# A change to a kernel

A Trainium2 kernel in raw Bass. Each change is traced through the code before it is run; then its result is given, and at the end why.

## The inputs

From the reference program:

~~~python
D_MODEL = 1024
BATCH = 1
SEQ = 256
DEPTH = 2
HEAD_DIM = 64
N_MIXERS = 4
GROUP_HEADS = D_MODEL // HEAD_DIM // N_MIXERS
GROUP_WIDTH = GROUP_HEADS * HEAD_DIM
MIX_WIDTH = N_MIXERS * GROUP_WIDTH
MLA_Q_RANK = 256
MLA_KV_RANK = 128
MLA_NOPE = 64
MLA_ROPE = 32
MLA_V = HEAD_DIM
DIL_CONFIGS = ((128, 1), (512, 4), (2048, 16))
DIFF_QK = HEAD_DIM // 2
DIFF_V = HEAD_DIM
D_FF_DENSE = 2816
N_EXPERTS = 8
TOP_K = 2
D_FF_EXPERT = 3584
N_DENSE = (DEPTH + 1) // 2
N_MOE = DEPTH // 2
ROPE_THETA = 10000.0
NORM_EPS = 1e-6
BLOCK = 128
NEG_INF = -1e30
IN_SIZES = (MLA_Q_RANK, MLA_KV_RANK, MLA_ROPE,
            GROUP_WIDTH, GROUP_WIDTH, GROUP_WIDTH,
            GROUP_WIDTH, GROUP_WIDTH, GROUP_WIDTH, GROUP_HEADS,
            GROUP_WIDTH, GROUP_WIDTH, GROUP_WIDTH)
IN_WIDTH = 2724
kernel_name = 'hybrid_parallel_group_decoder'
_drawn_inputs = setup_inputs
def setup_inputs(seed: int = 0) -> dict:
    key = jax.random.key(seed)
    ks = jax.random.split(key, 24)
    gain = lambda k, shape: 1.0 + _normal(k, shape, 0.01)
    return {
        'x': _normal(ks[0], (BATCH, SEQ, D_MODEL), 1.0),
        'g_mix': gain(ks[1], (DEPTH, D_MODEL)),
        'w_in': _normal(ks[2], (DEPTH, D_MODEL, IN_WIDTH), D_MODEL ** -0.5),
        'b_forget': _normal(ks[3], (DEPTH, GROUP_HEADS), 0.1),
        'g_q_lat': gain(ks[4], (DEPTH, MLA_Q_RANK)),
        'g_kv_lat': gain(ks[5], (DEPTH, MLA_KV_RANK)),
        'w_uq': _normal(ks[6], (DEPTH, MLA_Q_RANK, GROUP_HEADS * (MLA_NOPE + MLA_ROPE)), MLA_Q_RANK ** -0.5),
        'w_ukv': _normal(ks[7], (DEPTH, MLA_KV_RANK, GROUP_HEADS * (MLA_NOPE + MLA_V)), MLA_KV_RANK ** -0.5),
        'lambda_q1': _normal(ks[8], (DEPTH, DIFF_QK), 0.1),
        'lambda_k1': _normal(ks[9], (DEPTH, DIFF_QK), 0.1),
        'lambda_q2': _normal(ks[10], (DEPTH, DIFF_QK), 0.1),
        'lambda_k2': _normal(ks[11], (DEPTH, DIFF_QK), 0.1),
        'g_diff_sub': gain(ks[12], (DEPTH, DIFF_V)),
        'w_out': _normal(ks[13], (DEPTH, MIX_WIDTH, D_MODEL), MIX_WIDTH ** -0.5),
        'g_ffn': gain(ks[14], (DEPTH, D_MODEL)),
        'w_ffn_gate': _normal(ks[15], (N_DENSE, D_MODEL, D_FF_DENSE), D_MODEL ** -0.5),
        'w_ffn_up': _normal(ks[16], (N_DENSE, D_MODEL, D_FF_DENSE), D_MODEL ** -0.5),
        'w_ffn_down': _normal(ks[17], (N_DENSE, D_FF_DENSE, D_MODEL), D_FF_DENSE ** -0.5),
        'w_router': _normal(ks[18], (N_MOE, D_MODEL, N_EXPERTS), D_MODEL ** -0.5),
        'w_exp_gate': _normal(ks[19], (N_MOE, N_EXPERTS, D_MODEL, D_FF_EXPERT), D_MODEL ** -0.5),
        'w_exp_up': _normal(ks[20], (N_MOE, N_EXPERTS, D_MODEL, D_FF_EXPERT), D_MODEL ** -0.5),
        'w_exp_down': _normal(ks[21], (N_MOE, N_EXPERTS, D_FF_EXPERT, D_MODEL), D_FF_EXPERT ** -0.5),
        'g_final': gain(ks[22], (D_MODEL,)),
    }
def setup_inputs(seed=0):
    import zlib
    import numpy as np
    out = dict(_drawn_inputs(seed))
    spreads = {}
    factors = {'g_mix': 3.965,
     'g_q_lat': 8.0,
     'g_kv_lat': 8.0,
     'g_diff_sub': 16.034,
     'g_final': 31.929,
     'g_ffn': 5.279}
    for name, (base, spread) in spreads.items():
        noise = np.random.default_rng([zlib.crc32(name.encode()), seed]).standard_normal(out[name].shape)
        drawn = base * np.exp(spread * noise) if base else spread * noise
        out[name] = jnp.asarray(drawn.astype(out[name].dtype))
    for name, factor in factors.items():
        out[name] = (out[name] * factor).astype(out[name].dtype)
    return out
~~~

## The kernel

This version passes the check below. Parts that the changes do not touch are left out, as marked.

~~~python
import math
from contextlib import ExitStack
import concourse.bass as bass
import numpy as np
from concourse import mybir
F32 = mybir.dt.float32
F32R = mybir.dt.float32r
I32 = mybir.dt.int32
U32 = mybir.dt.uint32
ALU = mybir.AluOpType
ACT = mybir.ActivationFunctionType
AX = mybir.AxisListType
P = 128
D_MODEL, SEQ, DEPTH = 1024, 256, 2
TILES = SEQ // P
KC = D_MODEL // P
HEADS, HEAD_DIM = 4, 64
# ... lines 18 to 22 left out
D_FF, D_FF_EXPERT, EXPERTS = 2816, 3584, 8
# ... lines 24 to 32 left out
NZ = len(Z_COLS)
RING = 7
SLOT = 4096
FW = 512
FF_STEPS = -(-D_FF // FW)
EX_STEPS = D_FF_EXPERT // FW
EX_CHUNKS = 3 * EX_STEPS
# ... lines 40 to 100 left out
def _constants():
    p = np.arange(P)[:, None]
    d1 = P + p - np.arange(SEQ)[None, :]
    count = sum(((d1 >= 0) & (d1 % dil == 0) & (d1 <= win)).astype(int) for win, dil in DIL_CONFIGS)
    parts = [
# ... lines 106 to 114 left out
        ("empty", np.stack([0 * p, SEQ + p, 0 * p], axis=2).repeat(EXPERTS, axis=1).reshape(P, 3 * EXPERTS)),
    ]
    for half in (16, 32):
        inv = np.float32(10000.0) ** (-np.arange(half, dtype=np.float32) / np.float32(half))
        for t in range(TILES):
            ang = (np.arange(P, dtype=np.float32)[:, None] + P * t) * inv[None, :].astype(np.float32)
            parts += [(f"cos{half}_{t}", np.cos(ang)), (f"sin{half}_{t}", np.sin(ang)),
                      (f"nsin{half}_{t}", -np.sin(ang))]
    at = 0
    for name, a in parts:
        CONST[name] = (at, a.shape[1])
        at += a.shape[1]
    return np.ascontiguousarray(np.concatenate([a for _, a in parts], axis=1).astype(np.float32))
CONSTANTS = _constants()
ALL = slice(None)
def plan_chunks(w):
# ... lines 131 to 133 left out
    for l in range(DEPTH):
        for c in range(NZ):
# ... lines 136 to 139 left out
            if c == 2:
                chunks.append([(0, (KC, b - a + HEADS), slice(0, b - a), rows(w["w_in"][l][:, a:b])),
                               (0, (KC, b - a + HEADS), slice(b - a, None),
                                rows(w["w_in"][l][:, FCOL:FCOL + HEADS]))])
            else:
                chunks.append([(0, (KC, b - a), ALL, rows(w["w_in"][l][:, a:b]))])
        for h in range(2):
            chunks.append([(0, (KC, FW), ALL, rows(w["w_out"][l][:, h * FW:(h + 1) * FW]))])
        if l == 0:
            for kind, s in ff_order(FF_STEPS):
                a, b = s * FW, min((s + 1) * FW, D_FF)
                if kind == "d":
                    chunks.append([(0, ((b - a) // P, D_MODEL), ALL, rows(w["w_ffn_down"][0][a:b, :]))])
                else:
                    src = w["w_ffn_gate"] if kind == "g" else w["w_ffn_up"]
                    chunks.append([(0, (KC, b - a), ALL, rows(src[0][:, a:b]))])
    return chunks
def tasks(steps):
    order = ff_order(steps)
    out = {}
    for j in range(steps):
        at = order.index(("u", j))
        for what, n in (("silu", at), ("act", at + 1), ("parts", at + 2)):
            out.setdefault(min(n, len(order) - 1), []).append((what, j))
    return out
def ff_order(steps):
    out = []
    for s in range(steps):
        out += [("g", s), ("u", s)]
        if s:
            out.append(("d", s - 1))
    return out + [("d", steps - 1)]
UNITS = 4
EX_UNITS = 4 * EX_CHUNKS
assert EX_UNITS % UNITS == 0
# ... lines 175 to 179 left out
FF_AT = L_CHUNKS
L1_AT = L_CHUNKS + 3 * FF_STEPS
# ... lines 182 to 185 left out
EX_POS = {c: i for i, c in enumerate(ff_order(EX_STEPS))}
FF_POS = {c: FF_AT + i for i, c in enumerate(ff_order(FF_STEPS))}
HT_BASE = {0: 0, 2: 4, 3: 8}
def tile_half(n, b):
    return divmod(b, 2) if n % 2 else (b % 2, b // 2)
MIXER_CHUNKS = ["Z0", "Z1", "LM", "Z2", "Z3", "Z4", "Z5", "W0", "W1"]
def mixer_chunk(l, name):
# ... lines 193 to 201 stand in the diff
M1_SLOTS = (1, 2, 3, 0)
def slot_plan():
    ff = [FF_SLOTS[k % RING] for k in range(2 * RING)] + [4, 5, 6, 4]
    assert len(ff) == L1_AT - FF_AT
    return [m % RING_A for m in range(L_CHUNKS)] + ff + [M1_SLOTS[m % RING_A] for m in range(L_CHUNKS)]
SLOT_OF = slot_plan()
def chunk_slot(n):
    return SLOT_OF[n] if n < EX_AT else EX_SLOTS[(n - EX_AT) % RING]
def units_through(n):
    if FF_AT <= n < L1_AT:
        kind, s = ff_order(FF_STEPS)[n - FF_AT]
        return FF_UNIT[(kind, s)] + ff_quarters(s)
# ... lines 214 to 217 left out
def build(nc, w, out):
# ... lines 219 to 232 left out
    with ExitStack() as ctx:
        def sb(name, shape, dt=F32):
            return ctx.enter_context(nc.sbuf_tensor(name, shape, dt))
        def sem(name):
            return ctx.enter_context(nc.semaphore(name))
        ps = ctx.enter_context(nc.psum_tensor("ps", [P, 8, 512], F32))
# ... lines 239 to 242 left out
        split = sb("split", [P, UNITS, 2, 1024], F32R)
        hTs = sb("hTs", [P, 2, KC, SEQ], F32R)
        x = sb("x", [P, TILES, D_MODEL])
        hn = sb("hn", [P, TILES, D_MODEL])
        y = hn
        hT = sb("hT", [P, KC, SEQ])
        yTs = hTs
# ... lines 250 to 258 left out
        w_r = sb("w_r", [P, KC, EXPERTS])
# ... lines 260 to 288 left out
        wideT = mx("wideT", [P, 2, HEADS, SEQ])
        pairT = mx("pairT", [P, 2, 2, SEQ])
        E = mx("E", [P, 2, 1024])
        pT = mx("pT", [P, 2, 8, P])
        qA = z[:, :, 0:HEADS * QK_A]
        latn = E[:, :, :].rearrange("p a b -> p (a b)")[:, 0:TILES * 384].rearrange("p (t n) -> p t n", t=TILES)
        latT = pT[:, :, :, :].rearrange("p a b c -> p (a b c)")[:, 0:3 * SEQ].rearrange("p (c n) -> p c n", c=3)
        mixer_mem.close()
# ... lines 297 to 302 stand in the diff
        slots = sb("slots", [P, 2, TILES, EXPERTS])
        slot_f = sb("slot_f", [P, 2, TILES])
        slot_i = sb("slot_i", [P, 2, TILES], U32)
        facts = sb("facts", [P, 2, TILES, 3], U32)
        sel = sb("sel", [P, TILES, SLOTS])
        back_id = sb("back_id", [P, 1 + TILES])
        xgTs = [hTs[:, :, :, :].rearrange("p i c n -> p (i c n)")[:, b * 2 * KC * SLOTS:(b + 1) * 2 * KC * SLOTS].rearrange(
            "p (i c n) -> p i c n", i=2, c=KC) for b in range(2)]
        ex_actTs = [acts[:, :, b * FW:(b + 1) * FW].rearrange("p i (q n) -> p i q n", q=4) for b in range(2)]
        ex_act = [ff_act[:, b * FW:(b + 1) * FW] for b in range(2)]
        xg = hn[:, 0, :]
        ex_out = hn[:, 1, :]
        hn_d = nc.dram_tensor("hn_rows", (SEQ, D_MODEL), F32).ap()
        xy_d = nc.dram_tensor("xy_rows", (SEQ + P, D_MODEL), F32).ap()
# ... lines 317 to 370 left out
        hi_done = sem("hi_done")
        lo_done = sem("lo_done")
        unit_done = sem("unit_done")
        hTh_done = sem("hTh_done")
        hTl_done = sem("hTl_done")
        ff_sd = sem("ff_silu")
        ff_ad = sem("ff_act")
# ... lines 378 to 383 stand in the diff
        empty_done, empty_out = sem("empty_done"), sem("empty_out")
        hn_out, xy_out, xy_again = sem("hn_out"), sem("xy_out"), sem("xy_again")
        sel_done = sem("sel_done")
        slots_done = sem("slots_done")
        slots_out = sem("slots_out")
        meta_in = sem("meta_in")
        xg_in = sem("xg_in")
# ... lines 391 to 406 left out
        def gains(n):
            a = GAIN_AT["g_ffn" if n % 2 else "g_mix"] + (n // 2) * KC
            return g_cols[:, a:a + KC]
# ... lines 410 to 414 left out
        def mixer_part(l, j):
# ... lines 416 to 422 left out
            return n, ks, wid, slot_view(n, 0, (KC, wid))[:, ks[0]:ks[0] + 2, :]
# ... lines 424 to 430 left out
        def ex_unit(u, cols=1024):
            return split[:, u % UNITS, 0, 0:cols], split[:, u % UNITS, 1, 0:cols]
        def as_block(ap, n):
            return ap.rearrange("p (a b) -> p a b", a=n)
        def ff_parts(kind, s):
            n, nq = FF_POS[(kind, s)], ff_quarters(s)
            if kind == "d":
                w_c = slot_view(n, 0, (nq, D_MODEL))
                return [(FF_UNIT[(kind, s)] + q, w_c[:, q:q + 1, :]) for q in range(nq)]
            w_c = slot_view(n, 0, (KC, nq * P))
            return [(FF_UNIT[(kind, s)] + q, w_c[:, :, q * P:(q + 1) * P]) for q in range(nq)]
# ... lines 442 to 453 left out
        def _(sp):
# ... lines 455 to 475 left out
            for name in ("g_mix", "g_ffn"):
                a = GAIN_AT[name]
                first.append((g_rows[a:a + DEPTH * KC, :], w[name].rearrange("l (c p) -> (l c) p", p=P)))
# ... lines 479 to 485 left out
            for dst, src in first:
                sp.dma_start(dst, src).then_inc(first_in, 16)
# ... lines 488 to 499 left out
            for dst, src in small:
                sp.dma_start(dst, src).then_inc(small_in, 16)
# ... lines 502 to 507 left out
            def expert_chunk(i, e, c):
# ... lines 509 to 512 left out
                kind, s = ff_order(EX_STEPS)[c % EX_CHUNKS]
                if kind == "d":
                    dst = slot_view(n, 0, (4, D_MODEL))
                    src = down_w[:, bass.ds(e * FQ + 4 * s, 4), :]
                else:
                    dst = slot_view(n, 0, (KC, FW))
                    src = (gate_w if kind == "g" else up_w)[:, bass.ds(e * KC, KC), s * FW:(s + 1) * FW]
                sp.dma_start(dst, src).then_inc(slot_in[chunk_slot(n)], 16)
# ... lines 521 to 528 left out
            def store(r):
                for t in range(TILES):
                    sp.wait_ge(out_ready, r * TILES + t + 1)
                    sp.dma_start(out[0].rearrange("(t p) d -> p t d", p=P)[:, t, :], hn[:, t, :]).then_inc(stored, 16)
# ... lines 533 to 545 left out
        def _(pool):
# ... lines 547 to 551 left out
            def rsqrt_mean(dst, src, n, width, signal):
                link(pool.tensor_scalar(dst, src, 1.0 / n, EPS, ALU.mult, ALU.add))
                pool.tensor_tensor(dst, dst, half_neg[:, 0:width], ALU.pow).then_inc(signal, 1)
# ... lines 555 to 558 left out
            def rope_b_tile(l, t):
# ... lines 560 to 567 left out
                pool.tensor_tensor(v, a, b, ALU.add).then_inc(rope_b[l], 1)
            def mixer(l):
# ... lines 570 to 583 left out
                for t in range(TILES):
                    pool.wait_ge(z_done[l], 2 * 4 + t + 1)
                    q = z[:, t, QCOL:QCOL + GROUP].rearrange("p (h d) -> p h d", h=HEADS)
                    pool.tensor_scalar(qC[:, t, :, 0:HEAD_DIM], q, HEAD_DIM ** -0.5, None,
                                       ALU.mult).then_inc(augq_done[l], 1)
            def token_rows():
                for t in range(TILES):
                    pool.wait_ge(hn_done, TILES + t + 1)
                    pool.dma_start(hn_d[t * P:(t + 1) * P, :], hn[:, t, :]).then_inc(hn_out, 16)
# ... lines 593 to 610 left out
            def scatter(i):
                r, e = divmod(i, EXPERTS)
                pool.wait_ge(eo_done, 2 * (i + 1))
                pool.indirect_dma_start(xy_d, bass.IndirectOffsetOnAxis(ap=meta[:, r, e, 1:2], axis=0),
                                        ex_out, None, compute_op=ALU.add).then_inc(scattered, 16)
# ... lines 616 to 661 left out
        def _(act):
# ... lines 663 to 667 left out
            def squares(n, t):
                act.activation(hn[:, t, :], x[:, t, :], ACT.Square, accum_out=sumsq[:, n, t:t + 1]).then_inc(sq_done, 1)
            def norm(n):
# ... lines 671 to 675 left out
                if n == 1:
                    for b in range(4):
                        act.wait_ge(hT_ps, 4 * n + b + 1)
                        high(n, b, ps[:, 2 + b % 2, :].rearrange("p (c n) -> p c n", c=4))
                    dense_chunk("g", 0, 2, 4)
                else:
                    act.dma_start(xy_d[SEQ:SEQ + P, :], x[:, 0, :]).then_inc(xy_out, 16)
                    expert_chunk(0, 0, 2, 4)
            def mixer_high(l, j):
# ... lines 685 to 690 left out
                if v >= UNITS:
                    act.wait_ge(unit_done, v + 1 - UNITS)
                act.activation(as_block(ex_unit(v, 2 * wid)[0], 2), src, ACT.Copy).then_inc(hi_done, 1)
            def mixer(l):
                def z_chunk(c, t):
# ... lines 696 to 698 left out
                    else:
                        act.wait_ge(unit_done, mixer_unit(l, 4 * c + 3) + 1)
# ... lines 701 to 703 left out
                    if c == 2:
                        act.activation(z[:, t, FCOL:FCOL + HEADS], ps[:, t, b - a:b - a + HEADS], ACT.Copy, scale=rms)
                    if c == NZ - 1:
                        act.activation(kC[:, t, :, 0:HEAD_DIM], as_block(ps[:, t, 0:GROUP], HEADS), ACT.Copy,
# ... lines 708 to 710 left out
                    act.activation(z[:, t, a:b], ps[:, t, a - first:b - first], ACT.Copy,
# ... lines 712 to 720 left out
                def pt_copy(k, b):
                    act.wait_ge(pt_ps[l], pt_done(k) - pt_batches(k) + b + 1)
                    act.activation(pT[:, k % 2, 4 * b:4 * b + 4, :],
                                   ps[:, 7, :].rearrange("p (b n) -> p b n", b=4),
                                   ACT.Copy).then_inc(pt_ev[l], 1)
                def y_high(n):
# ... lines 727 to 732 left out
                    if step == "YB":
                        act.activation(yTs[:, 0, 2:4, :], bank.rearrange("p (c n) -> p c n", c=2),
                                       ACT.Copy).then_inc(yh_done[l], 1)
                    elif step == "Y0":
                        act.activation(yTs[:, 0, 6:8, tok], src[:, 0:2], ACT.Copy, scale=g_sub[:, l:l + 1])
                        act.activation(yTs[:, 0, 0:2, tok], src[:, 2:4], ACT.Copy).then_inc(yh_done[l], 1)
                    else:
                        act.activation(yTs[:, 0, 4:6, tok], src, ACT.Copy).then_inc(yh_done[l], 1)
                def latent_products(step, t):
                    if step == "LMq":
                        act.wait_ge(lm_ps[l], 2 * t + 1)
                        act.activation(qA[:, t, :], ps[:, LM_BANK[t], 0:HEADS * QK_A], ACT.Copy).then_inc(uq_done[l], 1)
                    else:
                        act.wait_ge(lm_ps[l], 2 * t + 2)
                        kv = ps[:, LM_BANK[t] + 1, :].rearrange("p (h d) -> p h d", h=HEADS)
                        act.activation(kA[:, t, :, 0:NOPE], kv[:, :, 0:NOPE], ACT.Copy)
                        act.activation(vA[:, t, :].rearrange("p (h d) -> p h d", h=HEADS),
                                       kv[:, :, NOPE:], ACT.Copy).then_inc(ukv_done[l], 1)
# ... lines 751 to 782 left out
                        expert_chunk(0, 0, at[0], at[0] + 1)
            def dense_chunk(kind, s, first=0, last=4):
                n = FF_POS[(kind, s)]
                if first == 0:
                    act.wait_ge(slot_in[chunk_slot(n)], landed[n])
                for v, src in ff_parts(kind, s)[first:last]:
                    if v >= UNITS:
# ... lines 790 to 795 stand in the diff
                                i * EX_LAND + (landed_ex[c % EX_CHUNKS] + (c // EX_CHUNKS) * EX_LAND))
                for u in range(first, last):
                    v = EX_BASE + 4 * c + u
                    act.wait_ge(unit_done, i * EX_UNITS + (v + 1 - UNITS))
                    act.activation(ex_unit(v)[0], ex_part(c, u), ACT.Copy).then_inc(hi_done, 1)
            def high(n, b, src):
                t, half = tile_half(n, b)
                act.activation(hTs[:, 0, 4 * half:4 * half + 4, t * P:(t + 1) * P], src, ACT.Copy).then_inc(hTh_done, 1)
            def high_hT(n, b):
                t, half = tile_half(n, b)
                act.wait_ge(hT_done, HT_BASE[n] + b + 1)
                high(n, b, hT[:, 4 * half:4 * half + 4, t * P:(t + 1) * P])
            def dense_ff():
                after = tasks(FF_STEPS)
                for n, (kind, s) in enumerate(ff_order(FF_STEPS)):
                    if n:
                        dense_chunk(kind, s)
# ... lines 813 to 823 stand in the diff
                                act.wait_ge(unit_done, FF_UNIT[("d", j - 1)] + ff_quarters(j - 1))
                            act.activation(acts[:, 0, 0:nq * SEQ], ff_act[:, 0:nq * SEQ], ACT.Copy).then_inc(ff_ah, 1)
            def silu(n):
                i, j = divmod(n, EX_STEPS)
                act.wait_ge(unit_done, i * EX_UNITS + EX_BASE + 4 * EX_POS[("g", j)] + 4)
                if n >= 2:
                    act.wait_ge(actT_ps, n - 1)
                act.activation(ex_act[n % 2], ps[:, 0, :], ACT.Silu).then_inc(silu_done, 1)
            def act_high(n):
                act.wait_ge(actT_ps, n + 1)
                act.activation(ex_actTs[n % 2][:, 0], ps[:, 4 + n % 2, :].rearrange("p (q n) -> p q n", q=4),
                               ACT.Copy).then_inc(acth_done, 1)
            def token_high(i):
                act.wait_ge(xg_ps, i + 1)
                act.activation(xgTs[i % 2][:, 0], xg_bank(), ACT.Copy).then_inc(xgh_done, 1)
            def put_out(i, h):
                if h == 0:
                    act.wait_ge(unit_done, (i + 1) * EX_UNITS + EX_BASE)
# ... lines 842 to 846 left out
                act.activation(ex_out[:, xcols(h)], ps[:, 2 + h, :], ACT.Copy, scale=gate_of(i)).then_inc(eo_done, 1)
            def expert_items(first):
                after = tasks(EX_STEPS)
                last = first + EXPERTS - 1
                for i in range(first, last + 1):
                    for c in range(1, EX_CHUNKS):
# ... lines 853 to 862 left out
                        for what, j in after.get(c, ()):
                            if what == "silu":
                                silu(i * EX_STEPS + j)
                            elif what == "parts" and j < EX_STEPS - 1:
# ... lines 867 to 893 left out
            count = act.value_load(most_i[0:1, 0:1], min_val=0, max_val=SEQ)
# ... lines 895 to 901 left out
        def _(dve):
# ... lines 903 to 907 left out
            def turned(n, b):
# ... lines 909 to 911 left out
                dve.tensor_tensor(hT[:, 4 * half:4 * half + 4, t * P:(t + 1) * P],
                                  ps[:, 2 + b % 2, :].rearrange("p (c n) -> p c n", c=4), g,
                                  ALU.mult).then_inc(hT_done, 1)
            def token_rows(n, t):
                dve.wait_ge(grow_in, 16 if n == 1 else 32)
                dve.wait_ge(rstd_done, TILES * n + t + 1)
                dve.scalar_tensor_tensor(hn[:, t, :], x[:, t, :], rstd[:, n, t:t + 1], g_row[:, :],
                                         ALU.mult, ALU.mult).then_inc(hn_done, 1)
            def norm_ff():
                token_rows(1, 0)
                token_rows(1, 1)
                for b in range(4):
# ... lines 924 to 926 left out
                    low(hTs[:, 1, at[0], at[1]], ps[:, 2 + b % 2, :].rearrange("p (c n) -> p c n", c=4),
                        hTs[:, 0, at[0], at[1]], hTl_done)
# ... lines 929 to 931 left out
            def mixer_low(l, j):
                v = mixer_unit(l, j)
                _, _, wid, src = mixer_part(l, j)
                high, lo = ex_unit(v, 2 * wid)
                dve.wait_ge(hi_done, v + 1)
                low(as_block(lo, 2), src, as_block(high, 2), lo_done)
# ... lines 938 to 948 left out
            def mixer(l):
# ... lines 950 to 952 left out
                def latents():
# ... lines 954 to 968 left out
                    for t in range(TILES):
                        dve.tensor_scalar(latn[:, t, 0:Q_RANK], z[:, t, CQ:CQ + Q_RANK],
                                          lat_r[:, t, 0:1], None, ALU.mult)
                        dve.tensor_scalar(latn[:, t, Q_RANK:], z[:, t, CKV:CKV + KV_RANK],
                                          lat_r[:, t, 1:2], None, ALU.mult).then_inc(lat_done[l], 1)
# ... lines 974 to 989 left out
                def mask(k):
# ... lines 991 to 995 left out
                    dve.scalar_tensor_tensor(e, s, SCALE[g], bc(m, 1, [P, n, nk]), ALU.mult,
                                             ALU.add).then_inc(mask_done[l], 1)
# ... lines 998 to 1016 left out
                def output(k):
# ... lines 1018 to 1021 left out
                    dst = y[:, t, c0:c0 + nh * HEAD_DIM]
# ... lines 1023 to 1038 left out
                def squares_d():
# ... lines 1040 to 1042 left out
                    dve.tensor_reduce(d_ss[:, :], tmp_a[:, :].rearrange("p (h d) -> p h d", h=8), AX.X,
                                      ALU.add).then_inc(d_sq[l], 1)
                def norm_d():
                    dve.wait_ge(d_rs[l], 1)
                    for t in range(TILES):
                        dve.tensor_tensor(yd[:, t], yd[:, t], bc(d_r[:, 4 * t:4 * t + 4], 2, [P, HEADS, HEAD_DIM]),
                                          ALU.mult).then_inc(yd_done[l], 1)
                def y_low(n):
# ... lines 1051 to 1055 left out
                    if step == "YB":
                        low(yTs[:, 1, 2:4, :], bank.rearrange("p (c n) -> p c n", c=2), yTs[:, 0, 2:4, :], bt_done[l])
                    elif step == "Y0":
                        dve.scalar_tensor_tensor(yTs[:, 1, 6:8, tok], src[:, 0:2], g_sub[:, l:l + 1],
                                                 yTs[:, 0, 6:8, tok].bitcast(F32), ALU.mult, ALU.subtract)
                        low(yTs[:, 1, 0:2, tok], src[:, 2:4], yTs[:, 0, 0:2, tok], bt_done[l])
                    else:
                        low(yTs[:, 1, 4:6, tok], src, yTs[:, 0, 4:6, tok], bt_done[l])
                def latents_turned(t):
                    src = batch(BATCH["LT"][t])[:, 0:3 * P].rearrange("p (c n) -> p c n", c=3)
                    a = GAIN_AT["latent"] + 3 * l
                    dve.tensor_tensor(latT[:, :, t * P:(t + 1) * P], src, bc(g_cols[:, a:a + 3], 2, [P, 3, P]),
                                      ALU.mult).then_inc(bt_done[l], 1)
# ... lines 1069 to 1080 left out
                def forget_sums():
                    src = batch(BATCH["CS"][0])[:, 0:TILES * HEADS].rearrange("p (t h) -> p t h", t=TILES)
                    dve.tensor_copy(qC[:, :, :, HEAD_DIM], src)
                    dve.tensor_scalar(kC[:, :, :, HEAD_DIM + 1], src, -1.0, None, ALU.mult).then_inc(bt_done[l], 1)
                def add_out(t, h):
                    if t == 0:
                        dve.wait_ge(w_ps[l], h + 1)
                    else:
                        dve.wait_ge(unit_done, mixer_unit(l, MIX_UNITS - 2 + h) + 1)
                    ins = dve.tensor_tensor(x[:, t, xcols(h)], x[:, t, xcols(h)], ps[:, W_BANK[h][t], :], ALU.add)
# ... lines 1091 to 1148 left out
                    elif step == "X":
                        add_out(*divmod(at[0], 2))
            def low(dst, src, high, signal):
                dve.tensor_tensor(dst, src, high.bitcast(F32), ALU.subtract).then_inc(signal, 1)
            def dense_chunk(kind, s, first=0, last=4):
                for v, src in ff_parts(kind, s)[first:last]:
                    n = src.shape[1]
# ... lines 1156 to 1161 stand in the diff
                    high, lo = ex_unit(v)
                    dve.wait_ge(hi_done, i * EX_UNITS + (v + 1))
                    low(lo, ex_part(c, u), high, lo_done)
            def low_hT(n, b):
                t, half = tile_half(n, b)
                dve.wait_ge(hTh_done, 4 * n + b + 1)
                at = (slice(4 * half, 4 * half + 4), slice(t * P, (t + 1) * P))
                low(hTs[:, 1, at[0], at[1]], hT[:, at[0], at[1]], hTs[:, 0, at[0], at[1]], hTl_done)
            def dense_ff():
                dense_chunk("g", 0, 2, 4)
                after = tasks(FF_STEPS)
                for n, (kind, s) in enumerate(ff_order(FF_STEPS)):
                    if n:
                        dense_chunk(kind, s)
                    for what, j in after.get(n, ()):
# ... lines 1177 to 1186 stand in the diff
                mixer_low(1, 0)
                mixer_low(1, 1)
                dve.wait_ge(x_done, 2)
                for t in range(TILES):
                    for h in range(2):
                        if (t, h) == (TILES - 1, 1):
                            dve.wait_ge(unit_done, FF_BASE + FF_UNITS)
                        else:
                            dve.wait_ge(ff_ps, 2 * t + h + 1)
                        ins = dve.tensor_tensor(x[:, t, xcols(h)], x[:, t, xcols(h)], ps[:, 4 + 2 * t + h, :], ALU.add)
                    ins.then_inc(x_done, 1)
            def route_tile(t):
                dve.wait_ge(logit_ps, t + 1)
                dve.wait_ge(rstd_done, TILES * 3 + t + 1)
                link(dve.tensor_scalar(logits[:, t, :], ps[:, t, 0:EXPERTS], rstd[:, 3, t:t + 1], None,
                                       ALU.mult))
# ... lines 1203 to 1209 left out
                dve.tensor_tensor(chosen[:, t, :], hot[:, 0, t, :], hot[:, 1, t, :], ALU.add).then_inc(chosen_done, 1)
            def place_tile(t):
                dve.wait_ge(rank_ps, t + 1)
                link(dve.tensor_tensor(place[:, t, :], ps[:, 4 + t, 0:EXPERTS], chosen[:, t, :], ALU.mult))
                dve.tensor_scalar(sel[:, t, :], cst("iota1"), place[:, t, 0:1], None, ALU.is_equal).then_inc(sel_done, 1)
            def slot_facts():
                dve.wait_ge(route_exp, 1)
                for j in range(2):
                    ins = dve.scalar_tensor_tensor(slots[:, j], place[:, :, :], float(EXPERTS),
                                                   bc(cst("iota8_m8"), 1, [P, TILES, EXPERTS]), ALU.mult, ALU.add)
                link(ins)
                for j in range(2):
                    ins = dve.tensor_tensor(slots[:, j], slots[:, j], hot[:, j], ALU.mult)
                link(ins)
                link(dve.tensor_reduce(slot_f[:, :, :], slots[:, :, :, :], AX.X, ALU.add))
# ... lines 1225 to 1228 left out
                link(dve.tensor_scalar(route[:, 2, :], route[:, 1, :], 1.0, None, ALU.add))
                gates = facts[:, :, :, 2].bitcast(F32)
                link(dve.reciprocal(gates[:, 0, :], route[:, 2, :]))
                dve.tensor_tensor(gates[:, 1, :], route[:, 1, :], gates[:, 0, :], ALU.mult).then_inc(slots_done, 1)
# ... lines 1233 to 1246 left out
            def back_rows():
                dve.wait_ge(meta_in, 16 * ROUNDS)
                link(dve.tensor_copy(back_id[:, 0:1], meta[:, 0, LAST_ITEM, 1:2]))
                for t in range(TILES):
                    ins = dve.tensor_scalar(back_id[:, t + 1:t + 2], back_id[:, 0:1], float(1 - P * t), None, ALU.add)
# ... lines 1252 to 1255 left out
            def act_times(n):
                i, j = divmod(n, EX_STEPS)
                dve.wait_ge(silu_done, n + 1)
                dve.wait_ge(unit_done, i * EX_UNITS + EX_BASE + 4 * EX_POS[("u", j)] + 4)
                dve.tensor_tensor(ex_act[n % 2], ex_act[n % 2], ps[:, 1, :], ALU.mult).then_inc(act_done, 1)
            def act_low(n):
                dve.wait_ge(acth_done, n + 1)
                low(ex_actTs[n % 2][:, 1], ps[:, 4 + n % 2, :].rearrange("p (q n) -> p q n", q=4),
                    ex_actTs[n % 2][:, 0], actl_done)
            def token_low(i):
                dve.wait_ge(xgh_done, i + 1)
                low(xgTs[i % 2][:, 1], xg_bank(), xgTs[i % 2][:, 0], xgT_done)
            def expert_items(first):
                after = tasks(EX_STEPS)
                last = first + EXPERTS - 1
                for i in range(first, last + 1):
                    for c in range(1, EX_CHUNKS):
# ... lines 1273 to 1282 left out
                        if "parts" in now:
                            act_low(now["parts"])
# ... lines 1285 to 1290 left out
            def add_last():
                dve.wait_ge(unit_done, EXPERTS * EX_UNITS + EX_BASE)
                dve.wait_ge(scattered, 16 * LAST_ITEM)
                dve.tensor_scalar(ex_out[:, xcols(1)], ps[:, 3, :], gate_of(LAST_ITEM), None, ALU.mult).then_inc(eo_done, 1)
                for t in range(TILES):
                    dve.wait_ge(x_back[t], 16)
                    for h in range(2):
                        dve.wait_ge(back_ps, 2 * t + h + 1)
                        ins = dve.tensor_tensor(x[:, t, xcols(h)], x[:, t, xcols(h)], ps[:, 4 * t + h, :], ALU.add)
                    ins.then_inc(x_done, 1)
            def final_rows(n):
                dve.wait_ge(grow_in, 48)
                for t in range(TILES):
                    dve.wait_ge(rstd_done, TILES * n + t + 1)
                    dve.scalar_tensor_tensor(hn[:, t, :], x[:, t, :], rstd[:, n, t:t + 1], g_row[:, :],
                                             ALU.mult, ALU.mult).then_inc(out_ready, 1)
# ... lines 1307 to 1348 left out
        def _(pe):
# ... lines 1350 to 1369 left out
            def three(dst, a, b, first, last):
                for i, (ia, ib) in enumerate(((0, 0), (0, 1), (1, 0))):
                    ins = pe.matmul(dst, a[ia], b[ib], start=(first and i == 0), stop=(last and i == 2))
                return ins
            def mixer(l):
# ... lines 1375 to 1383 left out
                def z_unit(j, tiles=range(TILES)):
                    c, u = divmod(j, 4)
                    ks, wid, parts = mixer_parts(j)
# ... lines 1387 to 1389 left out
                    for t in tiles:
# ... lines 1391 to 1401 left out
                        elif t == TILES - 1:
                            ins.then_inc(unit_done, 1)
                def w_unit(j):
                    h, _ = W_UNITS[j - 4 * NZ]
                    ks, _, parts = mixer_parts(j)
# ... lines 1407 to 1415 left out
                    ins.then_inc(unit_done, 1)
                def w_end(t):
                    pe.wait_ge(bt_done[l], BATCH["YC"][t] + 1)
                    for h in range(2):
                        ks, _, parts = mixer_parts(4 * NZ + 6 + h)
                        y_times_w(h, t, ks, parts).then_inc(unit_done if t else w_ps[l], 1)
# ... lines 1422 to 1575 left out
            def dense_ff():
                pe.wait_ge(hTl_done, 8)
                def down(q, t, h, parts, first, last):
                    a = q * SEQ + t * P
                    return three(ps[:, 4 + 2 * t + h, :], [acts[:, i, a:a + P] for i in range(2)],
                                 [p[:, xcols(h)] for p in parts], first, last)
                def last_down(nq):
                    units = []
                    for q in range(nq):
                        v = FF_UNIT[("d", FF_STEPS - 1)] + q
                        pe.wait_ge(lo_done, v + 1)
                        units.append(ex_unit(v))
                    for t in range(TILES):
                        for h in range(2):
                            for q, parts in enumerate(units):
                                ins = down(q, t, h, parts, False, q == nq - 1)
                                if (t, h) == (TILES - 1, 1):
                                    ins.then_inc(unit_done, 1)
                            if (t, h) != (TILES - 1, 1):
                                ins.then_inc(ff_ps, 1)
                for kind, s in ff_order(FF_STEPS):
# ... lines 1597 to 1606 stand in the diff
                    for q in range(nq):
                        v = FF_UNIT[(kind, s)] + q
                        pe.wait_ge(lo_done, v + 1)
                        parts = ex_unit(v)
                        if kind == "d":
                            for t in range(TILES):
# ... lines 1613 to 1623 stand in the diff
                for t in range(TILES):
                    pe.wait_ge(hT_done, HT_BASE[3] + 2 * t + 2)
                    for k in range(KC):
                        ins = pe.matmul(ps[:, t, 0:EXPERTS], hT[:, k, t * P:(t + 1) * P], w_r[:, k, :],
                                        start=(k == 0), stop=(k == KC - 1))
                    ins.then_inc(logit_ps, 1)
                for t in range(TILES):
# ... lines 1631 to 1634 left out
            def first_tokens():
                pe.wait_ge(hn_done, 2 * TILES)
                pe.wait_ge(sel_done, TILES)
                for c in range(KC):
                    for t in range(TILES):
                        ins = pe.matmul(xg_bank()[:, c, :], hn[:, t, c * P:(c + 1) * P], sel[:, t, :],
# ... lines 1641 to 1644 left out
            def turn_tokens(i):
                pe.wait_ge(xg_in, i * 16)
                pe.wait_ge(xgT_done, i)
                for c in range(KC):
# ... lines 1649 to 1654 left out
            def product(i, kind, j):
                n, bank = i * EX_STEPS + j, 0 if kind == "g" else 1
                if n:
                    pe.wait_ge(silu_done if kind == "g" else act_done, n)
                for u in range(4):
                    parts = unit(i, EX_POS[(kind, j)], u)
                    for k in range(2):
                        ins = three(ps[:, bank, :], [xgTs[i % 2][:, h, 2 * u + k, :] for h in range(2)],
                                    [p[:, k * FW:(k + 1) * FW] for p in parts],
                                    u == 0 and k == 0, u == 3 and k == 1)
                    ins.then_inc(unit_done, 1)
# ... lines 1666 to 1672 left out
            def down(i, j, quarters):
# ... lines 1674 to 1679 left out
                for q in quarters:
                    parts = unit(i, EX_POS[("d", j)], q)
                    for h in range(2):
                        ins = three(ps[:, 2 + h, :], [ex_actTs[n % 2][:, p, q, :] for p in range(2)],
                                    [p[:, xcols(h)] for p in parts],
                                    j == 0 and q == 0, j == EX_STEPS - 1 and q == 3)
                    ins.then_inc(unit_done, 1)
            def expert_items(first):
                after = tasks(EX_STEPS)
                last = first + EXPERTS - 1
                for i in range(first, last + 1):
                    pe.wait_ge(xgT_done, i + 1)
                    for c, (kind, s) in enumerate(ff_order(EX_STEPS)):
                        if c == TURN_AT and i < last:
                            turn_tokens(i + 1)
                        if kind == "d" and s == EX_STEPS - 2:
# ... lines 1696 to 1698 left out
                        elif kind == "d":
                            down(i, s, range(4))
                        else:
                            product(i, kind, s)
# ... lines 1703 to 1724 left out
            count = pe.value_load(most_i[0:1, 0:1], min_val=0, max_val=SEQ)
# ... lines 1726 to 1750 left out
~~~

## The check

Each version is built for the chip and then run in the instruction-level simulator with its race detector on. The run must end, and the outputs must be finite and agree with the reference within bounds. A version can fail by a data race, a semaphore race, a deadlock, NaN or inf, wrong values, a read of memory that it has not written, or a refusal by the build. The simulator fills memory that was never written with NaN and refuses most reads of bytes that still belong to an earlier tile.

## Change 1, to the kernel above

~~~diff
--- before.py
+++ after.py
@@ -193,9 +193,12 @@
     return (L1_AT if l else 0) + MIXER_CHUNKS.index(name)
 def mixer_unit(l, j):
     return (M1_BASE if l else 0) + j
+def ff_sums(s, q):
+    return 4 * s + q + 1
 def ff_quarters(s):
     return min(4, (D_FF - s * FW) // P)
 FF_UNIT = {c: FF_BASE + sum(ff_quarters(s) for _, s in ff_order(FF_STEPS)[:i]) for i, c in enumerate(ff_order(FF_STEPS))}
+FF_SUM_OF = {FF_UNIT[(kind, s)] + q: (kind, s, q) for kind, s in ff_order(FF_STEPS) if kind != "d" for q in range(ff_quarters(s))}
 RING_A = 4
 FF_SLOTS = (1, 2, 4, 5, 6, 3, 0)
 EX_SLOTS = (2, 3, 4, 5, 6, 0, 1)
@@ -297,6 +300,7 @@
         ring_b = sb("ring_b", [P, RING - RING_A, SLOT])
         acts = sb("acts", [P, 2, 4 * SEQ], F32R)
         ff_act = sb("ff_act", [P, 4 * SEQ])
+        ff_up = sb("ff_up", [P, 4 * SEQ])
         chosen = sb("chosen", [P, TILES, EXPERTS])
         place = sb("place", [P, TILES, EXPERTS])
         place_2 = sb("place_2", [P, TILES, 1])
@@ -378,6 +382,8 @@
         ff_ah = sem("ff_ah")
         ff_al = sem("ff_al")
         ff_ps = sem("ff_ps")
+        ff_gs, ff_us = sem("ff_gate_sum"), sem("ff_up_sum")
+        ff_gr, ff_ur = sem("ff_gate_rest"), sem("ff_up_rest")
         logit_ps, top_done, route_exp, chosen_done = sem("logit_ps"), sem("top_done"), sem("route_exp"), sem("chosen_done")
         rank_ps, count_ps, count_done = sem("rank_ps"), sem("count_ps"), sem("count_done")
         grow_in = sem("grow_in")
@@ -790,6 +796,16 @@
                         act.wait_ge(unit_done, v + 1 - UNITS)
                     dst = ex_unit(v, src.shape[1] * src.shape[2])[0]
                     act.activation(as_block(dst, src.shape[1]), src, ACT.Copy).then_inc(hi_done, 1)
+                    if v - UNITS in FF_SUM_OF:
+                        product_rest(*FF_SUM_OF[v - UNITS])
+            def product_rest(kind, s, q):
+                act.wait_ge(unit_done, FF_UNIT[(kind, s)] + q + 1)
+                if kind == "g" and s:
+                    act.wait_ge(ff_al, s)
+                elif s:
+                    act.wait_ge(ff_ad, s)
+                dst = (ff_act if kind == "g" else ff_up)[:, q * SEQ:(q + 1) * SEQ]
+                act.activation(dst, ps[:, q, SEQ:2 * SEQ], ACT.Copy).then_inc(ff_gr if kind == "g" else ff_ur, 1)
             def expert_chunk(i, c, first=0, last=4):
                 if first == 0:
                     act.wait_ge(slot_in[chunk_slot(EX_AT + c)],
@@ -813,11 +829,8 @@
                     for what, j in after.get(n, ()):
                         nq = ff_quarters(j)
                         if what == "silu":
-                            act.wait_ge(unit_done, FF_UNIT[("g", j)] + nq)
-                            if j:
-                                act.wait_ge(ff_al, j)
-                            act.activation(ff_act[:, 0:nq * SEQ].rearrange("p (b n) -> p b n", n=512),
-                                           ps[:, 0:nq // 2, :], ACT.Silu).then_inc(ff_sd, 1)
+                            act.wait_ge(ff_gs, ff_sums(j, nq - 1))
+                            act.activation(ff_act[:, 0:nq * SEQ], ff_act[:, 0:nq * SEQ], ACT.Silu).then_inc(ff_sd, 1)
                         elif what == "parts":
                             act.wait_ge(ff_ad, j + 1)
                             if j:
@@ -1156,6 +1169,12 @@
                     high, lo = ex_unit(v, n * src.shape[2])
                     dve.wait_ge(hi_done, v + 1)
                     low(as_block(lo, n), src, as_block(high, n), lo_done)
+                    if v - UNITS in FF_SUM_OF:
+                        product_sum(*FF_SUM_OF[v - UNITS])
+            def product_sum(kind, s, q):
+                dve.wait_ge(ff_gr if kind == "g" else ff_ur, ff_sums(s, q))
+                dst = (ff_act if kind == "g" else ff_up)[:, q * SEQ:(q + 1) * SEQ]
+                dve.tensor_tensor(dst, dst, ps[:, q, 0:SEQ], ALU.add).then_inc(ff_gs if kind == "g" else ff_us, 1)
             def expert_chunk(i, c, first=0, last=4):
                 for u in range(first, last):
                     v = EX_BASE + 4 * c + u
@@ -1177,10 +1196,9 @@
                         nq = ff_quarters(j)
                         if what == "act":
                             dve.wait_ge(ff_sd, j + 1)
-                            dve.wait_ge(unit_done, FF_UNIT[("u", j)] + nq)
-                            dve.tensor_tensor(ff_act[:, 0:nq * SEQ].rearrange("p (b n) -> p b n", n=512),
-                                              ff_act[:, 0:nq * SEQ].rearrange("p (b n) -> p b n", n=512),
-                                              ps[:, 2:2 + nq // 2, :], ALU.mult).then_inc(ff_ad, 1)
+                            dve.wait_ge(ff_us, ff_sums(j, nq - 1))
+                            dve.tensor_tensor(ff_act[:, 0:nq * SEQ], ff_act[:, 0:nq * SEQ], ff_up[:, 0:nq * SEQ],
+                                              ALU.mult).then_inc(ff_ad, 1)
                         elif what == "parts":
                             dve.wait_ge(ff_ah, j + 1)
                             low(acts[:, 1, 0:nq * SEQ], ff_act[:, 0:nq * SEQ], acts[:, 0, 0:nq * SEQ], ff_al)
@@ -1597,10 +1615,6 @@
                     nq = ff_quarters(s)
                     if kind == "d":
                         pe.wait_ge(ff_al, s + 1)
-                    elif kind == "g" and s:
-                        pe.wait_ge(ff_sd, s)
-                    elif s:
-                        pe.wait_ge(ff_ad, s)
                     if (kind, s) == ("d", FF_STEPS - 1):
                         last_down(nq)
                         continue
@@ -1613,11 +1627,16 @@
                                 for h in range(2):
                                     ins = down(q, t, h, parts, s == 0 and q == 0, False)
                         else:
-                            first = 0 if kind == "g" else 2
-                            dst = ps[:, first + q // 2, (q % 2) * SEQ:(q % 2 + 1) * SEQ]
+                            if kind == "u":
+                                pe.wait_ge(ff_gs, ff_sums(s, q))
+                            elif s:
+                                pe.wait_ge(ff_us, ff_sums(s - 1, q))
+                            high, lo = parts
                             for k in range(KC):
-                                ins = three(dst, [p[:, k * P:(k + 1) * P] for p in parts],
-                                            [hTs[:, i, k, :] for i in range(2)], k == 0, k == KC - 1)
+                                pe.matmul(ps[:, q, :].rearrange("p (i n) -> p i n", i=2), high[:, k * P:(k + 1) * P],
+                                          hTs[:, :, k, :], start=(k == 0), stop=False)
+                                ins = pe.matmul(ps[:, q, 0:SEQ], lo[:, k * P:(k + 1) * P], hTs[:, 0, k, :],
+                                                start=False, stop=(k == KC - 1))
                         ins.then_inc(unit_done, 1)
             def router():
                 pe.wait_ge(small_in, SMALL_IN)
~~~

### Trace

1. The diff, hunk by hunk.
   - `ff_sums(s, q) = 4*s + q + 1` and `FF_SUM_OF` (gate/up unit number to `(kind, s, q)`) are added.
   - `ff_up` is added in SBUF: [P, 1024] F32, 4096 bytes per partition.
   - Semaphores `ff_gs`, `ff_us`, `ff_gr`, `ff_ur` are added.
   - ACT `dense_chunk` calls `product_rest` for unit v-4 after splitting unit v. It copies `ps[:, q, 256:512]` to `ff_act` or `ff_up`.
   - ACT silu waits on `ff_gs` and works in place on `ff_act`. The waits on `unit_done` and `ff_al` go.
   - DVE `dense_chunk` calls `product_sum` for unit v-4, which adds `ps[:, q, 0:256]`.
   - DVE act waits on `ff_us` and multiplies `ff_act` by `ff_up`.
   - PE loses its waits on `ff_sd` and `ff_ad`.
   - PE gate and up products now both use banks 0 to 3, one bank per quarter, with waits on `ff_gs` and `ff_us`.

2. Unit numbers. FF_STEPS = ceil(2816/512) = 6. `ff_quarters` is 4 for s = 0..4 and (2816-2560)/128 = 2 for s = 5. `ff_order` gives g0(0) u0(1) g1(2) u1(3) d0(4) g2(5) u2(6) d1(7) ... g5(14) u5(15) d4(16) d5(17). With b = FF_BASE: g0 = b..b+3, u0 = b+4..b+7, g1 = b+8..b+11, u1 = b+12..b+15, d0 = b+16..b+19.

3. `tasks(6)`: for j = 0, at = 1, so silu 0 is at 1, act 0 at 2, parts 0 at 3. For j = 1, at = 3: silu 1 at 3, act 1 at 4, parts 1 at 5. The list at 3 is parts 0, then silu 1. For j = 5: silu at 15, act at 16, parts at 17.

4. PE operands. The first matmul writes `ps[:, q, :]` viewed as 2 x 256, 512 fp32, one 2 KiB bank, which the Trainium skill's PSUM page allows. The moving operand `hTs[:, :, k, :]` is also 2 x 256. The second adds lo times high into columns 0:256. Only k = 0 of the first has `start=True`, and it covers all 512 columns. The two halves sum to hi·hi + lo·hi and hi·lo, the same three products as `three`. The values are right if both halves are added.

5. First trip, n = 0. The g0 splits are units b..b+3. v-4 lies before the FF units and is not in `FF_SUM_OF`, so no rest is issued. PE runs g0 with no sum wait, since `elif s:` is false.

6. n = 1, chunk u0. ACT splits b+4, then `product_rest("g", 0, 0)` waits for `unit_done` and copies bank 0. No `ff_al` wait applies with s = 0. DVE runs low(b+4), then `product_sum`, whose wait `ff_gr >= 1` is met. PE for u0 q0 waits `ff_gs >= 1`, met before it overwrites bank 0. After four trips `ff_gs` = 4. ACT silu 0 waits `ff_gs >= 4` and goes on, raising `ff_sd` to 1. The chain closes.

7. n = 2, chunk g1. ACT splits b+8..b+11 and issues the rests of u0 into `ff_up`; s = 0 has no further wait. DVE sums them, `ff_us` = 4. DVE act 0 waits `ff_sd >= 1` and `ff_us >= 4`, both met, then raises `ff_ad` to 1. PE g1 q waits `ff_us >= q + 1`, met.

8. n = 3, chunk u1. Can `product_rest("g", 1, 0)` pass its wait? ACT splits b+12 and then finds v-4 = b+8 in `FF_SUM_OF` as ("g", 1, 0). The code reads `if kind == "g" and s: act.wait_ge(ff_al, s)`, so it waits `ff_al >= 1`.
   - The printed increment of `ff_al` is DVE's `low(acts[:, 1, 0:nq * SEQ], ..., ff_al)` under parts. Its first is parts 0, at n = 3, after DVE's own `dense_chunk("u", 1)`, behind `dve.wait_ge(ff_ah, j + 1)`, which is `ff_ah >= 1`.
   - `ff_ah` is raised by ACT's `act.activation(acts[:, 0, 0:nq * SEQ], ...).then_inc(ff_ah, 1)` under parts 0, also at n = 3. The `for what, j in after.get(n, ())` loop comes after `dense_chunk(kind, s)` in ACT's own stream.
   - ACT is inside that `dense_chunk`, on the `ff_al` wait, and the queue is FIFO. It never reaches parts 0. `ff_al` stays 0.

9. Could another engine break the circle? DVE, in `dense_chunk("u", 1)`, does low(b+12), then `product_sum("g", 1, 0)` waits `ff_gr >= ff_sums(1, 0) = 5`; `ff_gr` is 4 and only the stuck ACT copy raises it. PE waits `ff_gs >= 5` for u1 q0 and also stops. All three are stuck. Before the change the `ff_al >= 1` wait stood in silu 1, which follows parts 0 in the list at n = 3, so it was satisfiable. The rest moved that wait earlier than the task that feeds it.

10. A later trip, s = 2: g2's rests are issued in chunk u2, n = 6, and wait `ff_al >= 2`. Parts 1 is at n = 5, so that order would close. The up rests of s = 1 come in chunk d0, n = 4, and wait `ff_ad >= 1`, from act 0 at n = 2: closed.

11. Last trip, s = 5, where g5 and u5 have two units each. With g5 q0 = G, u5 is G+2, G+3 and d4 is G+4..G+7. During u5 the lagged units are G-2 and G-1, parts of d3, which are not in `FF_SUM_OF`. The rests and sums of g5 are issued with d4, at n = 16. But ACT silu 5 at n = 15 waits `ff_gs >= ff_sums(5, 1) = 22`, while g0..g4 gave only 20. ACT would stop before the d4 splits that issue those rests. This is a second, independent deadlock.

12. Remaining places. Bank reuse is ordered: ACT's rest precedes DVE's sum of the same bank through `ff_gr`/`ff_ur`, and PE returns to bank q only after `ff_gs`/`ff_us`. ACT and DVE therefore do not meet in one bank, and d units write banks 4 to 7. `ff_up` is first written by `product_rest("u", 0, q)`, before DVE reads it. Its 4096 bytes extend a region allocated after `mixer_mem.close()`; the total cannot be formed, since the allocations before it are left out. A refusal for space remains possible but unsupported.

13. Weighing. The n = 3 cycle is certain on every schedule: ACT waits for `ff_al`, DVE's feeder needs `ff_ah`, and ACT's own later instruction supplies it. It comes before the s = 5 cycle and before any value reaches an output. The forecast is a deadlock in the first layer's dense FFN, at the rest of g1 quarter 0.

Verdict before the run: it deadlocks (chance of passing: 3 in 100).

### Result

The version deadlocked.

~~~text
DeadlockException: Deadlock detected!
simulate(): machine quiescent with 58 timeline(s) still parked — deadlock:
  core 0 I-10865: parked on SemWait { wait: SyncWait { sync_type: semaphore, id: 202, ant_name: Some("ff_gate_sum"), wait_mode: sem_ge_imm, wait_value: Some(5), wait_reg: None }, receive_overhead_ns: 29 }
  core 0 I-11
~~~

## Trying a fix

Steps 8 and 9 found this fault: `ff_gate_sum` (202) at 5 is PE's wait for `ff_sums(1, 0)`. A repair must run parts 0 before chunk u1 and, for step 11's second cycle, silu 5 after d4's splits. Retiming dense tasks keeps both buffers guarded and the expert order intact.

~~~diff
--- before.py
+++ after.py
@@ -162,4 +162,13 @@
         for what, n in (("silu", at), ("act", at + 1), ("parts", at + 2)):
             out.setdefault(min(n, len(order) - 1), []).append((what, j))
+    return out
+def ff_tasks():
+    out = tasks(FF_STEPS)
+    order = ff_order(FF_STEPS)
+    first, last = order.index(("u", 1)), order.index(("u", FF_STEPS - 1))
+    out[first].remove(("parts", 0))
+    out[first - 1].append(("parts", 0))
+    out[last].remove(("silu", FF_STEPS - 1))
+    out[last + 1].insert(0, ("silu", FF_STEPS - 1))
     return out
 def ff_order(steps):
@@ -823,5 +832,5 @@
                 high(n, b, hT[:, 4 * half:4 * half + 4, t * P:(t + 1) * P])
             def dense_ff():
-                after = tasks(FF_STEPS)
+                after = ff_tasks()
                 for n, (kind, s) in enumerate(ff_order(FF_STEPS)):
                     if n:
@@ -1189,5 +1198,5 @@
             def dense_ff():
                 dense_chunk("g", 0, 2, 4)
-                after = tasks(FF_STEPS)
+                after = ff_tasks()
                 for n, (kind, s) in enumerate(ff_order(FF_STEPS)):
                     if n:
~~~

At n = 2 the order becomes act 0, parts 0, so `ff_al` reaches 1 before the rests of g1. At n = 16 the two rests and sums of g5 and of u5 come first, giving `ff_gs` = `ff_us` = 22, then silu 5 and act 5; parts 5 stays at 17. Every buffer wait remains. The open risk is that `ff_up` overlays mixer memory at bytes whose left-out uses cannot be checked. A pass is likely. Chance of passing: 85 in 100.

The patched version passed the check.

The run confirms that both circles are gone, though neither retiming was tested alone; a chip run was not made. The patch cures: every buffer wait stays. "A repair must run parts 0 before chunk u1" is too strong: a second gate buffer with its wait one step looser would also break the first circle, if SBUF has room for it. The second part of that sentence is too strong as well: silu 5 must follow the rests and sums of g5, and those could be issued ahead of d4's splits. The mixer-memory risk, which rested on left-out lines, did not show.

## Why change 1 failed

The deciding rule comes from the code: a stream cannot pass a wait whose increment depends on its own later instruction. In the passing kernel the `ff_al` wait stood in silu 1, after parts 0 in the task list. A chip would hang too: the waits are in the program, and the Trainium skill's PSUM page makes the ScalarE and VectorE queues strict FIFO.

The trace in hindsight. The forecast was right. Step 8 decided it, and step 9 named the wait that PE was parked on. Both hold.

Step 12's open doubt about space is settled: the failing version reached the simulator, so its `ff_up` fitted. The patched version keeps that buffer and passes.

Step 11's second deadlock was never reached, but its count holds: silu 5 needs 22 and only 20 sums come before it. The patched version moves silu 5 to n = 16, behind the sums of g5, and so does not meet it.

To carry over. When a wait moves from a scheduled task into an earlier chunk loop, list each engine's order around it and check that the awaited increment needs nothing later in the same stream. Where work lags by a fixed unit count, also test the short last step.
